# A change to a kernel

A Trainium2 kernel in raw Bass. Each change is traced through the code before it is run; then its result is given, and at the end why.

## The inputs

From the reference program:

~~~python
D_MODEL = 1024
BATCH = 1
SEQ = 512
DEPTH = 2
GRID_W = 64
CTX_LEN = 256
N_MIXERS = 2
N_A_LAYERS = (DEPTH + N_MIXERS - 1) // N_MIXERS
N_B_LAYERS = DEPTH // N_MIXERS
D_RNN = D_MODEL
CONV_W = 4
LRU_BLOCKS = 8
LRU_BLOCK = D_RNN // LRU_BLOCKS
LRU_C = 8.0
MLA_HEADS = 16
QK_NOPE = 64
QK_ROPE = 32
QK_DIM = QK_NOPE + QK_ROPE
V_DIM = 64
Q_LORA = 384
KV_LORA = 256
ROPE_FREQS = QK_ROPE // 4
ROPE_BASE = 10000.0
Q_BLOCK = 128
ATTN_SCALE = QK_DIM ** -0.5
N_EXPERTS = 16
D_EXPERT = 1024
CAPACITY_FACTOR = 2
EPS = 1e-6
kernel_name = "hybrid_rglru_mla_ecmoe_dit"
_drawn_inputs = setup_inputs
def setup_inputs(seed: int = 0) -> dict:
    key = jax.random.key(seed)
    ks = jax.random.split(key, 32)
    f32 = jnp.float32
    nrm = lambda k, shape, s: jax.random.normal(k, shape, f32) * s
    a0 = jax.random.uniform(ks[12], (N_A_LAYERS, 2, D_RNN), f32, 0.9, 0.999)
    return {
        "x": nrm(ks[0], (BATCH, SEQ, D_MODEL), 1.0),
        "c": nrm(ks[1], (BATCH, D_MODEL), 1.0),
        "ctx": nrm(ks[2], (BATCH, CTX_LEN, D_MODEL), 1.0),
        "c_ctx": nrm(ks[3], (D_MODEL,), 1.0),
        "ada_w": nrm(ks[4], (DEPTH, D_MODEL, 6 * D_MODEL), 0.5 * D_MODEL ** -0.5),
        "ada_b": nrm(ks[5], (DEPTH, 6 * D_MODEL), 0.01),
        "norm_mix": 1.0 + nrm(ks[6], (DEPTH, D_MODEL), 0.01),
        "norm_ffn": 1.0 + nrm(ks[7], (DEPTH, D_MODEL), 0.01),
        "norm_final": 1.0 + nrm(ks[8], (D_MODEL,), 0.01),
        "lru_w_in": nrm(ks[9], (N_A_LAYERS, D_MODEL, 2 * D_RNN), D_MODEL ** -0.5),
        "lru_conv_w": nrm(ks[10], (N_A_LAYERS, CONV_W, D_RNN), CONV_W ** -0.5),
        "lru_conv_b": nrm(ks[11], (N_A_LAYERS, D_RNN), 0.01),
        "lru_gate_w": nrm(ks[13], (N_A_LAYERS, 2, 2, LRU_BLOCKS, LRU_BLOCK, LRU_BLOCK), LRU_BLOCK ** -0.5),
        "lru_gate_b": nrm(ks[14], (N_A_LAYERS, 2, 2, D_RNN), 0.01),
        "lru_lambda": jnp.log(a0) - jnp.log1p(-a0),
        "lru_w_out": nrm(ks[15], (N_A_LAYERS, D_RNN, D_MODEL), D_RNN ** -0.5),
        "mla_w_in": nrm(ks[16], (N_B_LAYERS, D_MODEL, Q_LORA + KV_LORA + QK_ROPE), D_MODEL ** -0.5),
        "mla_q_norm": 1.0 + nrm(ks[17], (N_B_LAYERS, Q_LORA), 0.01),
        "mla_kv_norm": 1.0 + nrm(ks[18], (N_B_LAYERS, KV_LORA), 0.01),
        "mla_w_uq": nrm(ks[19], (N_B_LAYERS, Q_LORA, MLA_HEADS * QK_DIM), Q_LORA ** -0.5),
        "mla_w_ukv": nrm(ks[20], (N_B_LAYERS, KV_LORA, MLA_HEADS * (QK_NOPE + V_DIM)), KV_LORA ** -0.5),
        "mla_w_o": nrm(ks[21], (N_B_LAYERS, MLA_HEADS * V_DIM, D_MODEL), (MLA_HEADS * V_DIM) ** -0.5),
        "moe_router": nrm(ks[22], (DEPTH, D_MODEL, N_EXPERTS), D_MODEL ** -0.5),
        "moe_w_up": nrm(ks[23], (DEPTH, N_EXPERTS, D_MODEL, 2 * D_EXPERT), D_MODEL ** -0.5),
        "moe_w_down": nrm(ks[24], (DEPTH, N_EXPERTS, D_EXPERT, D_MODEL), D_EXPERT ** -0.5),
    }
def setup_inputs(seed=0):
    import zlib
    import numpy as np
    out = dict(_drawn_inputs(seed))
    spreads = {}
    factors = {'ctx': 2.748,
     'ada_b': 3.467,
     'norm_mix': 8.0,
     'norm_ffn': 8.0,
     'norm_final': 36.629,
     'lru_conv_b': 5.348,
     'lru_gate_b': 8.0,
     'mla_q_norm': 22.359,
     'mla_kv_norm': 24.216}
    for name, (base, spread) in spreads.items():
        noise = np.random.default_rng([zlib.crc32(name.encode()), seed]).standard_normal(out[name].shape)
        drawn = base * np.exp(spread * noise) if base else spread * noise
        out[name] = __import__('jax').numpy.asarray(drawn.astype(out[name].dtype))
    for name, factor in factors.items():
        out[name] = (out[name] * factor).astype(out[name].dtype)
    return out
~~~

## The kernel

This version passes the check below. Parts that the changes do not touch are left out, as marked.

~~~python
from contextlib import ExitStack
import numpy as np
import concourse.bass as bass
from concourse import mybir
ALU = mybir.AluOpType
ACT = mybir.ActivationFunctionType
F32 = mybir.dt.float32
F32R = mybir.dt.float32r
U32 = mybir.dt.uint32
AX_X = mybir.AxisListType.X
P = 128
RING = 8
BANK = 512
EPS = 1e-6
LRU_C = 8.0
# ... lines 16 to 20 left out
    def step(self, ins):
        self.n = self.n + 1
        ins.then_inc(self.sem, 1)
        self.eng.wait_ge(self.sem, self.n)
def build(nc, x, c, ctx, c_ctx, ada_w, ada_b, norm_mix, norm_ffn, norm_final, lru_w_in, lru_conv_w, lru_conv_b,
          lru_gate_w, lru_gate_b, lru_lambda, lru_w_out, mla_w_in, mla_q_norm, mla_kv_norm, mla_w_uq, mla_w_ukv,
          mla_w_o, moe_router, moe_w_up, moe_w_down, rope, out):
    TL, D = x.shape[1], x.shape[2]
    TC = ctx.shape[1]
    T = TL + TC
    KD = D // P
    TLT, TT = TL // P, T // P
    L, E = moe_router.shape[0], moe_router.shape[2]
    F = moe_w_down.shape[2]
    CAPL, CAPC = 2 * TL // E, 2 * TC // E
# ... lines 36 to 38 left out
    ROPE = mla_w_in.shape[2] - QL - KVL
    H = 16
    NOPE = mla_w_uq.shape[2] // H - ROPE
    QK = NOPE + ROPE
# ... lines 43 to 46 left out
    KQ, KKV = QL // P, KVL // P
    FQ = ROPE // 4
    SCALE = float(QK) ** -0.5
    CONV = lru_conv_w.shape[1]
    MODW = 2 * D
    MZ = QL + KVL + ROPE
# ... lines 53 to 56 left out
    normed = nc.dram_tensor("normed", [T, D], F32).ap()
    NCH = 21
    EARLY = (14, 15, 16, 17, 18, 19, 20)
# ... lines 60 to 68 stand in the diff
            slot_turns[slot] += 1
    blocks = [("u", 0), ("u", 1)]
    for n in range(KD):
# ... lines 72 to 75 left out
    def in_name(p):
        kind, n = blocks[p]
        return ("lru_in", n // 2 + (KD // 2 if kind == "u" else 0))
    SIDE = [(1, 0, 4), (1, 4, 8), (2, 0, 3), (2, 3, 6), (2, 6, 8), (3, 0, 3), (3, 3, 6), (3, 6, 8)]
    plan = [("in", 0), ("in", 1)]
    for n in range(KD):
# ... lines 82 to 90 left out
        if k1 == KD:
            plan.append(("turn", g))
        if n + 2 < KD:
            plan.append(("in", at_block["u", n + 2]))
    def plan_chunk(item):
        return {"in": lambda: in_name(item[1]), "gate": lambda: ("gate", item[2]), "ada": lambda: item, "turn": lambda: None}[item[0]]()
# ... lines 97 to 102 stand in the diff
        if name is not None and name not in place:
            slot = min(range(RING), key=lambda q: free_at[q])
            assert free_at[slot] < i
            chunk(name, slot)
            free_at[slot] = last_use[name]
    for j in range(4):
        slot = min(range(RING), key=lambda q: free_at[q])
        chunk(("lru_out", j), slot)
        free_at[slot] = len(plan) + j
    Y_SLOT = min(range(RING), key=lambda q: free_at[q])
    opened([Y_SLOT])
    free_at[Y_SLOT] = len(plan) + 4 + KD
    for k in range(KD):
        slot = min([q for q in range(RING) if q != Y_SLOT], key=lambda q: free_at[q])
        chunk(("ada", 4, k), slot)
        free_at[slot] = len(plan) + 4 + k
# ... lines 119 to 148 left out
    for slot in range(NCH):
        free_at[slot] = now + (2 if slot < 4 or slot in WO_SLOTS else 0 if slot < RING else 1 if slot in EARLY else 3)
    now += 4
    queue(expert_order(1), range(NCH))
    with ExitStack() as es:
        def sb(name, shape, dt=F32, st=es):
            return st.enter_context(nc.sbuf_tensor("sb_" + name, shape, dt))
        def sem(name):
            return es.enter_context(nc.semaphore(name))
        wide = es.enter_context(nc.psum_tensor("wide", [P, 4, BANK], F32))
        duo = es.enter_context(nc.psum_tensor("duo", [P, 2, BANK], F32))
# ... lines 160 to 169 left out
        pA = sb("pA", [P, 48])
        pB = sb("pB", [P, 96])
        modc = [sb("modc0", [P, 96]), sb("modc1", [P, 96])]
        cols = sb("cols", [P, 14, KD])
# ... lines 174 to 179 left out
        lam = sb("lam", [P, 8, 16])
# ... lines 181 to 186 left out
        st, (rowsA, rowsB) = phase(("rowsA", [P, P], F32), ("rowsB", [P, P], F32))
# ... lines 188 to 244 left out
        st, (xg, xT, sg, sg_c, hid, hid_c, hidT, hidT_c, ye, yc, yd, mod_a, mod_b, gffn, ring_x, modbias, silu_c) = phase(
            ("xg", [P, D], F32), ("xT", [P, KD, CAP[0]], F32), ("sg", [P, BANK], F32), ("sg_c", [P, BANK], F32),
            ("hid", [P, BANK], F32), ("hid_c", [P, BANK], F32), ("hidT", [P, 4, P], F32), ("hidT_c", [P, 4, 2 * CAPC], F32),
            ("ye", [P, D], F32), ("yc", [P, D], F32), ("yd", [P, BANK], F32), ("mod_a", [P, KD, CAP[0]], F32),
            ("mod_b", [P, KD, CAP[0]], F32), ("gffn", [P, D], F32),
            ("ring_x", [P, NCH - RING, 2048], F32), ("modbias", [P, 2, BANK], F32), ("silu_c", [P, KD, 32], F32))
# ... lines 251 to 265 left out
        landed = [sem(f"landed{s}") for s in range(NCH)]
        used = [sem(f"used{s}") for s in range(NCH)]
        s_const, s_parA, s_parB, s_router = [sem(n) for n in ("s_const", "s_parA", "s_parB", "s_router")]
        s_partr, s_pcol, s_silu_c = [sem(n) for n in ("s_partr", "s_pcol", "s_silu_c")]
        s_modev, s_modst, s_modtr, s_modcol = [sem(n) for n in ("s_modev", "s_modst", "s_modtr", "s_modcol")]
        s_bias = [sem("s_bias0"), sem("s_bias1")]
        s_x0 = [sem(f"s_x0{t}") for t in range(TT)]
        s_x = [sem(f"s_x{t}") for t in range(TT)]
        s_rms, s_xn, s_xtr, s_hTa, s_hTd = [sem(n) for n in ("s_rms", "s_xn", "s_xtr", "s_hTa", "s_hTd")]
# ... lines 275 to 309 left out
        s_dve, s_act = sem("s_dve"), sem("s_act")
        s_dloop = sem("s_dloop")
        NCONST = 16
        def ring_at(name):
            return chunk_at(place[name][0])
# ... lines 315 to 318 left out
        B_CONV, B_CB, B_GB, B_LAM = 0, CONV * KD, CONV * KD + KD, CONV * KD + KD + 4 * KD
        B_QN = B_LAM + 2 * KD
        B_KVN = B_QN + KQ
        NB = B_KVN + KKV
# ... lines 323 to 338 left out
        def out_w(lay, k):
            name = ("w_o" if lay else "lru_out", k // 2)
            half = slice((k % 2) * D, (k % 2 + 1) * D)
# ... lines 342 to 368 left out
        def turn_angles(eng, dst, src, n, t, done=None):
# ... lines 370 to 384 left out
        def cq_lo(k, t):
            at = t * KQ + k
# ... lines 387 to 390 left out
        def kv_w(g, k, part):
            cols_ = slice(g * BANK, (g + 1) * BANK)
            slot = place["ukv", k][0]
            at = slice(NOPE * part, NOPE * part + NOPE)
# ... lines 395 to 398 left out
        def mod_bank(i):
            return duo[:, 1, :] if i <= 3 else wide[:, 1, :] if i == 4 else wide[:, 3, :]
# ... lines 401 to 408 left out
        def unit(u):
            (pair, t), hh = divmod(u // 2, TLT), u % 2
            return 2 * pair + hh, t, pair, hh
        def in_weights(p):
            return ring_at(in_name(p)).rearrange("p (k n) -> p k n", k=KD)[:, :, (blocks[p][1] % 2) * P:(blocks[p][1] % 2 + 1) * P]
        def seg(a, i):
            return a[:, 0:TL] if i == 0 else a[:, TL:T]
# ... lines 416 to 427 stand in the diff
            def load(name, slot, before):
                if before >= 1:
                    sp.wait_ge(used[slot], before)
                dst = chunk_at(slot)
# ... lines 432 to 437 stand in the diff
                elif name[0] == "gate":
                    dst = dst.rearrange("p (n j) -> p n j", j=P)
                    src = lru_gate_w[0, name[1]].rearrange("g n k j -> k (g n) j")
                elif name[0] in ("lru_out", "w_o"):
                    dst = dst.rearrange("p (k n) -> p k n", k=2)
                    src = (lru_w_out if name[0] == "lru_out" else mla_w_o)[0]
                    src = src.rearrange("(k p) n -> p k n", p=P)[:, 2 * name[1]:2 * name[1] + 2, :]
                elif name[0] == "mla_in":
                    k0, k1 = MLA_K[name[1]]
                    dst = dst[:, 0:(k1 - k0) * MZ].rearrange("p (k n) -> p k n", n=MZ)
                    src = mla_w_in[0].rearrange("(k p) n -> p k n", p=P)[:, k0:k1, :]
                elif name[0] == "uq":
                    dst, src = dst[:, 0:H * QK], mla_w_uq[0, name[1] * P:(name[1] + 1) * P, :]
                elif name[0] == "ukv":
                    src = mla_w_ukv[0, name[1] * P:(name[1] + 1) * P, :]
                elif name[0] == "up":
                    src = moe_w_up[name[1], name[2], name[3] * P:(name[3] + 1) * P, :]
                elif name[0] == "down":
                    src = moe_w_down[name[1]].rearrange("e (c p r) n -> e c p (r n)", p=P, r=2)[name[2], name[3]]
                sp.dma_start(dst, src).then_inc(landed[slot], 16)
            def load_bias(i):
                lay, g = divmod(i, 3)
                if i == 0:
# ... lines 461 to 467 stand in the diff
            direct = set(range(RING, NCH)) - set(EARLY)
            def left_slot(slot):
                if slot == RING:
                    sp.wait_ge(s_o[1], TLT)
                elif slot == 10:
                    sp.wait_ge(s_nst[1], 16)
                elif slot == 11:
                    sp.wait_ge(s_nst[1], 48)
                    sp.wait_ge(s_xtr, 2 * (N0[3] + 3))
                elif slot == 12:
                    sp.wait_ge(s_nst[1], 64)
                    sp.wait_ge(s_log, LG0[1] + TLT)
            for name, slot, before in chunks:
                if name == ("up", 0, 0, 4):
                    sp.wait_ge(s_gath, 16)
                if name == ("down", 1, 0, 3):
                    sp.wait_ge(s_gath, 16 * E + 16)
                if name == ("uq", 0):
# ... lines 486 to 492 stand in the diff
                    left_slot(slot)
                load(name, slot, before)
                if name == ("ada", 3, 0):
                    for lay in range(L):
                        sp.dma_start(router[:, lay, :, 0:E], moe_router[lay].rearrange("(k p) e -> p k e", p=P)).then_inc(s_router, 16)
            for t in range(TLT):
                if t < 2:
                    sp.wait_ge(s_finp, t + 1)
                else:
                    sp.wait_ge(s_fin, t + 1)
                sp.dma_start(out_d[t * P:(t + 1) * P, :], xo[:, t, :]).then_inc(s_out, 16)
            sp.wait_ge(s_out, 16 * TLT)
        @block.tensor
        def _(pe):
            mm = nc.tensor.matmul
            def arrived(name):
                slot, n, _ = place[name]
                pe.wait_ge(landed[slot], 16 * n)
            def turn(dst, src, plain=False):
                n = src.shape[0]
                if plain:
                    return mm(dst, src, ident[0:n, 0:n], start=True, stop=True)
                return nc.tensor.transpose(dst, src, ident[0:n, 0:n])
            def idle_products(bank, n):
                for _ in range(n):
                    mm(bank[:, 0:P], ident[:], ident[:], start=True, stop=True)
# ... lines 519 to 525 stand in the diff
                    ins = mm(mod_bank(i)[32 * n:32 * n + 32, :], silu_c[:, k, :], w[:, n * BANK:(n + 1) * BANK],
                             start=k == 0, stop=k == KD - 1)
                    if n < len(owed):
# ... lines 529 to 537 stand in the diff
                pe.wait_ge(s_xn, N0[s] + t + 1)
                for half, s_ev in ((0, s_hTa), (1, s_hTd)):
                    if t >= 1:
                        pe.wait_ge(s_ev, N0[s] + t)
                    for k in range(4):
                        f = (4 * half + k) * P
                        ins = turn(turned[:, half, k * P:(k + 1) * P], stages[s]["xn"][:, t, f:f + P])
# ... lines 545 to 548 left out
            pe.wait_ge(s_parA, 64)
            turn(turned[:, 0, 0:48], rowsA[0:48, :]).then_inc(s_partr, 1)
            pe.wait_ge(s_parB, 96)
            turn(wide[:, 3, 0:NB], rowsB[0:NB, :]).then_inc(s_partr, 1)
            pe.wait_ge(s_silu_c, 1)
            pe.wait_ge(s_pcol, 1)
            for k in range(KD):
# ... lines 556 to 564 stand in the diff
                for n, (w, h) in enumerate(((w_hi0, hT_hi), (w_hi0, hT_lo), (w_lo0, hT_hi))):
                    for i in range(2):
                        ins = mm(banks[i], w[:, p % 2, k, :], seg(h[:, k, :], i),
# ... lines 568 to 571 left out
            def first_blocks(last):
                done = [last]
                for k in range(KD):
                    pe.wait_ge(s_hlo, k + 1)
                    for p in range(2):
                        if k == 0:
                            pe.wait_ge(s_wlo, p + 1)
# ... lines 579 to 584 stand in the diff
                    pe.wait_ge(s_sig, p)
                elif p >= 2:
                    kind, n = blocks[p - 2]
# ... lines 588 to 592 left out
            def gates(n, d):
# ... lines 594 to 607 left out
                mm(i_lat, w[:, KD + n, :], seg(xc, 0), start=True, stop=True).then_inc(s_gmm, 1)
# ... lines 609 to 627 left out
            def out_project(lay, s, names):
# ... lines 629 to 652 left out
                def product(t, k0, k1):
# ... lines 654 to 658 left out
                    for k in range(k0, k1):
# ... lines 660 to 664 left out
                        if t == n_t - 1 and k % 2 and k < KD - 1:
                            ins.then_inc(used[place[names[k // 2]][0]], 1)
                    if k1 == KD:
                        ins.then_inc(s_o[lay], 1)
                def logit_products(t):
                    pe.wait_ge(s_hTa, N0[s] + t + 1)
# ... lines 671 to 678 left out
                def turn_logits(t):
# ... lines 680 to 682 left out
                    turn(duo[:, 1, 0:P], logit_parts[:]).then_inc(s_logt, 1)
                first_two()
                product(2, 0, 4)
                turn_tile(s, 0)
# ... lines 687 to 693 stand in the diff
                product(3, 0, KD)
                turn_tile(s, 2)
                logit_products(1)
# ... lines 697 to 748 left out
            def experts(lay):
# ... lines 750 to 760 left out
                def add_rows(p, t, halves=(0, 1)):
                    if t == 0 and halves[0] == 0:
                        pe.wait_ge(s_ylo, p + 1)
                    for n in halves:
# ... lines 765 to 767 left out
                        half = slice(n * BANK, (n + 1) * BANK)
                        mm(wide[:, 2 + n, :], pick[:, t * P:(t + 1) * P], ye_hi[:, half], start=True, stop=False)
                        mm(wide[:, 2 + n, :], pick[:, t * P:(t + 1) * P], ye_lo[:, half], start=False, stop=True).then_inc(s_acc, 1)
                def up(e, first):
# ... lines 772 to 775 left out
                    for group in range(0, KD, KD):
                        for k in range(group, group + KD):
                            arrived(("up", lay, e, k))
                            w = ring_at(("up", lay, e, k))
                            for s in range(2):
                                for n in range(2):
                                    at = (2 * s + n) * BANK
# ... lines 783 to 789 left out
                        if lay == 0:
                            for k in range(group, group + KD):
# ... lines 792 to 795 left out
                                ins.then_inc(used[place["up", lay, e, k][0]], 1)
                def turn_hid(e, parts):
                    banks = duo if lay == 0 and e == 0 else turned
                    pe.wait_ge(s_hid, done + e + 1)
                    if banks is turned:
                        pe.wait_ge(s_xgT, 2 * done + parts)
                    if lay == 0:
                        for kk in range(4):
                            at = 2 * P * (kk // 2) + kk % 2
                            turn(banks[:, 1, kk * P:(kk + 1) * P], hid_c[:, at:at + 2 * P - 1:2])
                    for kk in range(4):
                        at = 2 * P * (kk // 2) + kk % 2
# ... lines 808 to 815 left out
                def down(e):
# ... lines 817 to 822 left out
                    for h in range(2):
                        for c in (2 * h, 2 * h + 1):
# ... lines 825 to 830 left out
                            if lay == 1:
                                ins.then_inc(used[place["down", lay, e, c][0]], 1)
                                if e >= 2 and e % 2 == 0 and e < E - 2:
                                    add_rows(e // 2 - 1, c)
                    if lay == 0:
                        for c in range(4):
                            w = ring_at(("down", lay, e, c)).rearrange("p (r n) -> p r n", r=2)
                            for r in range(2):
                                for n in range(2):
                                    at = (2 * r + n) * CAPC
                                    ins = mm(both[at:at + CAPC, :], hidT_c[:, 2 * (c % 2) + r, c // 2 * CAPC:(c // 2 + 1) * CAPC],
                                             w[:, r, n * BANK:(n + 1) * BANK], start=c == 0, stop=c == 3)
# ... lines 843 to 849 stand in the diff
                    turn_rows(1, None)
                    idle_products(wide[:, 3, :], 8)
                turn_hid(0, 4 if lay == 0 else 2)
# ... lines 853 to 876 left out
            idle_products(duo[:, 0, :], 7)
            for step in range(TT + 1):
                if step < TT:
                    t = step
                    if t >= 2:
# ... lines 882 to 888 stand in the diff
                    for k in range(KD):
                        if t == 0:
                            pe.wait_ge(s_wlo, MLA_W0 + k + 1)
# ... lines 892 to 897 left out
                        if t == TT - 1 and k in (2, 5):
                            ins.then_inc(used[place[("mla_in", k // 3)][0]], 1)
# ... lines 900 to 902 left out
                if step >= 1:
# ... lines 904 to 911 left out
                    for k in range(KKV):
                        ins = turn(duo[:, 1, k * P:(k + 1) * P], cqn[:, t % 2, QL + k * P:QL + (k + 1) * P])
                        if step == TT and k == 0:
                            ins.then_inc(used[place[("mla_in", 2)][0]], 1)
# ... lines 916 to 921 left out
            for g in range(NG):
                def k_project(j):
# ... lines 924 to 928 left out
                    for k in range(KKV):
# ... lines 930 to 933 left out
                        if g == NG - 1 and j == TLT - 2 and k == 0:
                            ins.then_inc(used[place["uq", KQ - 1][0]], 1)
# ... lines 936 to 1047 left out
        def _(act):
# ... lines 1049 to 1058 left out
                x_ready(act, s, t)
                chain.step(fn(stages[s]["xn"][:, t, :], stages[s]["x"][:, t, :], ACT.Square, accum_out=stat[:, 0, t:t + 1]))
                fn(stat[:, 1, t:t + 1], stat[:, 0, t:t + 1], ACT.Sqrt, bias=eps[:, 0:1], scale=1.0 / D).then_inc(s_rms, 1)
# ... lines 1062 to 1073 stand in the diff
            def plain(t):
                act.wait_ge(s_xtr, 2 * t + 1)
                fn(areaL[:, 0:4, t * P:(t + 1) * P], turned[:, 0, :].rearrange("p (k n) -> p k n", k=4), ACT.Copy).then_inc(s_hTa, 1)
# ... lines 1077 to 1081 left out
            def in_hi(p):
                slot, n, _ = place[in_name(p)]
                act.wait_ge(landed[slot], 16 * n)
                if p >= 2:
                    act.wait_ge(s_z, p - 1)
                fn(w_hi0[:, p % 2], in_weights(p), ACT.Copy).then_inc(s_whi, 1)
            act.wait_ge(s_pcol, 3)
            fn(lam[:, 1, :], lam[:, 0, :], ACT.Exp, scale=-1.0).then_inc(s_silu_c, 1)
            act.wait_ge(s_hTd, TT)
            for k in range(KD):
                if k == 0:
# ... lines 1093 to 1098 stand in the diff
                chain.step(ins)
                fn(seg(areaL[:, k, :], 1), seg(areaL[:, k, :], 1), ACT.Identity,
                   bias=cols[:, 8, k:k + 1], scale=cols[:, 1, k:k + 1]).then_inc(s_hhi, 1)
# ... lines 1102 to 1111 left out
            act.wait_ge(s_pcol, 2)
            centre(0)
            in_hi(2)
            for n in range(KD):
# ... lines 1116 to 1131 left out
                act.wait_ge(s_pcol, 4)
                for d in range(2):
                    u, at = 2 * n + d, d * KD + n
# ... lines 1135 to 1137 left out
                    fn(SQ[:, u % 2, :], RT[:, u % 3, :], ACT.Exp, scale=lam[:, 5, at:at + 1]).then_inc(s_tanh, 1)
                for d in range(2):
                    u, at = 2 * n + d, d * KD + n
# ... lines 1141 to 1219 left out
            def experts(lay):
                M = CAP[lay]
                done = lay * E
                def silu(e):
                    slot, _, n = place["up", lay, e, KD - 1]
                    act.wait_ge(used[slot], n)
# ... lines 1226 to 1235 left out
                def output_rows(e):
                    slot, _, n = place["down", lay, e, 3]
                    act.wait_ge(used[slot], n)
# ... lines 1239 to 1266 left out
                hidden(E - 1)
                if lay == 0:
                    output_rows(E - 2)
# ... lines 1270 to 1276 stand in the diff
                act.wait_ge(landed[slot], 16 * n)
                fn(hi, w, ACT.Copy).then_inc(s_whi, 1)
            def mla_rows(t):
                modulate(2, t)
                h, hi, _ = mla_lhs(t)
                act.wait_ge(s_hTa, N0[2] + t + 1)
                act.wait_ge(s_hTd, N0[2] + t + 1)
                fn(hi, h, ACT.Copy).then_inc(s_hhi, 1)
            def query_weights_hi(g, k):
                if g == 0:
                    slot, n, _ = place["uq", k]
                    act.wait_ge(landed[slot], 16 * n)
# ... lines 1289 to 1292 left out
            def key_value_weights_hi(g, k):
                if g == 0:
                    slot, n, _ = place["ukv", k]
                    act.wait_ge(landed[slot], 16 * n)
# ... lines 1297 to 1406 left out
        def _(dve):
# ... lines 1408 to 1410 left out
            def mark(s_, n):
                v.memset(marks[:, marked[0]:marked[0] + 1], 1.0).then_inc(s_, n)
                marked[0] += 1
# ... lines 1414 to 1425 left out
            def ada_read(i):
                name = ("ada", i, KD - 1)
                dve.wait_ge(used[place[name][0]], place[name][2])
                dve.wait_ge(s_bias[i % 2], 32 * (i // 2 + 1))
                v.tensor_tensor(modbias[:, i % 2, :], mod_bank(i), modbias[:, i % 2, :], ALU.add).then_inc(s_modev, 1)
            def columns(a, scale, shift, gain):
                chain.step(v.scalar_tensor_tensor(cols[:, a, :], scale, 1.0, gain, ALU.add, ALU.mult))
# ... lines 1433 to 1446 stand in the diff
                    for v_ in range(1 if s == 3 else 2):
                        at = v_ * 48 + (3 * KD if is_ffn else 0)
                        columns(2 * s + v_, mc[:, at + KD:at + 2 * KD], mc[:, at:at + KD], gain)
                mark(s_modcol, 1)
            dve.wait_ge(s_const, NCONST)
            dve.wait_ge(s_partr, 1)
            v.tensor_copy(pA[:], turned[:, 0, 0:48]).then_inc(s_pcol, 1)
            dve.wait_ge(s_pcol, 1)
# ... lines 1455 to 1495 stand in the diff
                v.tensor_tensor(hT_lo[:, k, :], areaL[:, k, :], hT_hi[:, k, :].bitcast(F32), ALU.subtract).then_inc(s_hlo, 1)
            def convolve(n):
                b = 2 * (at_block["u", n] % 2)
                xc, u = XC[:, n % 2, :], [wide[:, b, :], wide[:, b + 1, 0:TC]]
                tap = lambda j: pB[:, B_CONV + j * KD + n:B_CONV + j * KD + n + 1]
# ... lines 1501 to 1510 left out
            def scans(n, d):
# ... lines 1512 to 1515 left out
                if d == 0:
                    chain.step(v.tensor_tensor_scan(h[:, TL:T], a[:, TL:T], x_in[:, TL:T], 0.0, ALU.mult, ALU.add))
                    chain.step(v.tensor_tensor_scan(h[:, 0:TL], a[:, 0:TL], x_in[:, 0:TL], h[:, T - 1:T], ALU.mult, ALU.add))
                else:
# ... lines 1520 to 1525 stand in the diff
                if n + 1 < KD:
                    convolve(n + 1)
# ... lines 1528 to 1533 left out
                for d in range(2):
                    u = 2 * n + d
                    dve.wait_ge(s_tanh, u + 1)
                    v.scalar_tensor_tensor(XT[:, u % 3, :], SQ[:, u % 2, :], 1.0, XT[:, u % 3, :], ALU.add, ALU.mult).then_inc(s_v, 1)
# ... lines 1538 to 1560 left out
            def residual(lay, s, t):
# ... lines 1562 to 1570 left out
                v.tensor_tensor(stages[s]["x"][:, t, :], stages[s]["x"][:, t, :], o, ALU.add).then_inc(s_x1, 1)
# ... lines 1572 to 1578 left out
            def added(i, t, n, bank):
                half = slice(n * BANK, (n + 1) * BANK)
# ... lines 1581 to 1612 left out
            def sort_round(r, rows):
                at = slice(8 * r, 8 * r + 8)
# ... lines 1615 to 1655 left out
            def experts(lay):
# ... lines 1657 to 1680 left out
                def output_rows(e):
# ... lines 1682 to 1685 left out
                    if lay == 1:
                        own = slice(e % 2 * CAPL, (e % 2 + 1) * CAPL)
                        for n in (1, 0):
                            src, half = slice(n * CAPL, (n + 1) * CAPL), slice(n * BANK, (n + 1) * BANK)
# ... lines 1690 to 1874 left out
            for g in range(NG):
                def q_tile(g, t):
# ... lines 1877 to 1884 left out
                    for o, (_, a_, b_, op) in enumerate(rest):
                        for pair in range(2):
                            heads = slice(2 * pair, 2 * pair + 2)
                            half = q_tok[:, pair, 1:3, 0:ROPE].rearrange("p b (a h f) -> p b a h f", a=2, h=2)[:, :, :, o, :]
# ... lines 1889 to 1976 left out
        def _(pool):
# ... lines 1978 to 1991 left out
            g_.memset(silu_c[:], 0.0).then_inc(s_const, 1)
# ... lines 1993 to 1996 left out
            g_.memset(modbias[:], 0.0).then_inc(s_const, 1)
# ... lines 1998 to 2000 left out
            for dst, src in (
                (rowsB[B_CONV:B_CB], lru_conv_w.rearrange("a w (k q) -> (a w k) q", q=P)),
                (rowsB[B_CB:B_GB], lru_conv_b.rearrange("a (k q) -> (a k) q", q=P)),
                (rowsB[B_GB:B_LAM], lru_gate_b.rearrange("a d g (k q) -> (a d g k) q", q=P)),
                (rowsB[B_LAM:B_QN], lru_lambda.rearrange("a d (k q) -> (a d k) q", q=P)),
                (rowsB[B_QN:B_KVN], mla_q_norm.rearrange("a (k q) -> (a k) q", q=P)),
                (rowsB[B_KVN:NB], mla_kv_norm.rearrange("a (k q) -> (a k) q", q=P)),
            ):
# ... lines 2009 to 2015 stand in the diff
                pool.wait_ge(s_modst, 32 * (i + 1))
            for i in range(4):
                mod_store(i)
            pool.wait_ge(s_z, 2 * KD)
            for t in range(TT):
                src = x_d[t * P:(t + 1) * P, :] if t < TLT else ctx_d[(t - TLT) * P:(t - TLT + 1) * P, :]
                pool.dma_start(stages[1]["x"][:, t, :], src).then_inc(s_x[t], 16)
            for v_ in range(2):
                pool.dma_start(gmix[:, v_, :], mods[0, v_:v_ + 1, 2 * D:3 * D].to_broadcast([P, D])).then_inc(s_bcast[0], 16)
# ... lines 2025 to 2039 left out
            def experts(lay):
# ... lines 2041 to 2043 left out
                def gains():
                    for v_, lo, hi in ((0, 0, CAPL), (1, CAPL, M)):
                        pool.dma_start(gffn[lo:hi, :], mods[0, v_:v_ + 1, 5 * D:6 * D].to_broadcast([hi - lo, D])).then_inc(s_scat, 16)
# ... lines 2047 to 2125 left out
~~~

## The check

Each version is built for the chip and then run in the instruction-level simulator with its race detector on. The run must end, and the outputs must be finite and agree with the reference within bounds. A version can fail by a data race, a semaphore race, a deadlock, NaN or inf, wrong values, a read of memory that it has not written, or a refusal by the build. The simulator fills memory that was never written with NaN and refuses most reads of bytes that still belong to an earlier tile. The race detector takes semaphore waits and drains, with what follows from them, as order. Queue order serves between TensorE's matmuls and transposes, except in the row-tile case below; on another engine it does not order a compute instruction's write after an earlier compute instruction's read, whatever the distance. It also counts as data races, when nothing orders them, two engines on one PSUM bank and 32-partition quadrant, reads included; two matmuls from different row tiles of one tiling mode into one bank and quadrant; and two Pool instructions in which different Q7 cores both read or both write the same 16 partitions, the cores being counted from each operand's start partition. A wait on an engine's compute instruction covers its earlier compute instructions. Most reads of SBUF or PSUM bytes last written under another tensor's name are refused, padding included.

## Change 1, to the kernel above

~~~diff
--- before.py
+++ after.py
@@ -60,9 +60,10 @@
     chunks, slot_loads, slot_turns = [], [0] * NCH, [0] * NCH
     place = {}
     def chunk(name, slot):
-        place[name] = (slot, slot_loads[slot] + 1, slot_turns[slot] + 1)
+        parts = 2 if name[0:2] == ("ada", 0) else 1
+        place[name] = (slot, slot_loads[slot] + parts, slot_turns[slot] + 1)
         chunks.append((name, slot, slot_turns[slot]))
-        slot_loads[slot] += 1
+        slot_loads[slot] += parts
         slot_turns[slot] += 1
     def opened(slots):
         for slot in slots:
@@ -97,6 +98,9 @@
     last_use = {plan_chunk(item): i for i, item in enumerate(plan)}
     free_at = [k - KD for k in range(RING)]
     for k in range(KD):
+        if k == KD // 2:
+            chunk(in_name(0), 0)
+            free_at[0] = last_use[in_name(0)]
         chunk(("ada", 0, k), k)
     for i, item in enumerate(plan):
         name = plan_chunk(item)
@@ -416,12 +420,6 @@
         block = es.enter_context(nc.Block())
         @block.sync
         def _(sp):
-            for dst, src in (
-                (rowsA[0:8], c.rearrange("b (k q) -> (b k) q", q=P)), (rowsA[8:16], c_ctx.rearrange("(k q) -> k q", q=P)),
-                (rowsA[16:32], norm_mix.rearrange("l (k q) -> (l k) q", q=P)),
-                (rowsA[32:48], norm_ffn.rearrange("l (k q) -> (l k) q", q=P)),
-            ):
-                sp.dma_start(dst, src).then_inc(s_parA, 16)
             for t in range(TT):
                 src = x_d[t * P:(t + 1) * P, :] if t < TLT else ctx_d[(t - TLT) * P:(t - TLT + 1) * P, :]
                 sp.dma_start(stages[0]["x"][:, t, :], src).then_inc(s_x0[t], 16)
@@ -432,6 +430,12 @@
                 if name[0] == "ada":
                     lay, g = divmod(name[1], 3)
                     src = ada_w[lay, name[2] * P:(name[2] + 1) * P, g * MODW:(g + 1) * MODW]
+                    if name[1] == 0:
+                        h, j = divmod(name[2], KD // 2)
+                        for q in range(2):
+                            src = ada_w[0, (2 * j + q) * P:(2 * j + q + 1) * P, 0:MODW].rearrange("p (s h c) -> h p s c", s=2, h=2)[h]
+                            sp.dma_start(dst[:, q * D:(q + 1) * D].rearrange("p (s c) -> p s c", s=2), src).then_inc(landed[slot], 16)
+                        return
                 elif name[0] == "lru_in":
                     dst = dst.rearrange("p (k n) -> p k n", k=KD)
                     src = lru_w_in[0].rearrange("(k p) n -> p k n", p=P)[:, :, name[1] * 256:(name[1] + 1) * 256]
@@ -461,7 +465,7 @@
                     sp.wait_ge(s_const, NCONST)
                 if i >= 2:
                     sp.wait_ge(s_modst, 32 * (i - 1))
-                    sp.wait_ge(s_modtr, i - 1)
+                    sp.wait_ge(s_modtr, i)
                 for v_ in range(2):
                     sp.dma_start(modbias[v_:P:32, i % 2, :],
                                  ada_b[lay, g * MODW:(g + 1) * MODW].rearrange("(n f) -> n f", f=BANK)).then_inc(s_bias[i % 2], 16)
@@ -486,7 +490,7 @@
                     sp.wait_ge(s_scat, 32 + 16 * E)
                     for t in range(TT):
                         sp.dma_start(x_b[:, t, :], stream[t * P:(t + 1) * P, :]).then_inc(s_x0[t], 16)
-                if name[0] == "ada" and name[2] == KD - 1:
+                if name[0] == "ada" and name[2] == (KD - 1 if name[1] else 2):
                     load_bias(name[1])
                 if name[0] in ("up", "down") and name[1] == 1 and slot in direct:
                     direct.remove(slot)
@@ -519,7 +523,7 @@
             def ada_chunk(i, k, *owed):
                 owed = [d for d in owed if d is not None]
                 if i >= 1 and k == 0:
-                    pe.wait_ge(s_modcol, i)
+                    pe.wait_ge(s_modcol, i + 1)
                 arrived(("ada", i, k))
                 w = ring_at(("ada", i, k))
                 for n in range(4):
@@ -529,9 +533,26 @@
                         ins.then_inc(owed[n], 1)
                 ins.then_inc(used[place[("ada", i, k)][0]], 1)
             def turn_mods(i):
-                pe.wait_ge(s_modev, i + 1)
+                pe.wait_ge(s_modev, i + 2)
                 for j in range(4):
                     ins = turn(mod_bank(i)[:, j * P:(j + 1) * P], modbias[:, i % 2, j * P:(j + 1) * P])
+                ins.then_inc(s_modtr, 1)
+            def first_mods(k):
+                h, j = divmod(k, KD // 2)
+                arrived(("ada", 0, k))
+                w = ring_at(("ada", 0, k)).rearrange("p (q s c) -> p q s c", q=2, s=2)
+                for q in range(2):
+                    for i in range(2):
+                        n = 2 * i + h
+                        ins = mm(mod_bank(0)[32 * n:32 * n + 32, :], silu_c[:, 2 * j + q, :], w[:, q, i, :],
+                                 start=j == 0 and q == 0, stop=j == KD // 2 - 1 and q == 1)
+                ins.then_inc(used[place[("ada", 0, k)][0]], 1)
+            def turn_first_mods(h):
+                pe.wait_ge(s_modev, h + 1)
+                if h:
+                    pe.wait_ge(s_modcol, h)
+                for j in range(4):
+                    ins = turn(duo[:, 0, j * P:(j + 1) * P], modbias[:, 0, j * P:(j + 1) * P])
                 ins.then_inc(s_modtr, 1)
             def turn_tile(s, t, *owed):
                 owed = list(owed)
@@ -556,9 +577,11 @@
                 if k < TT // 2:
                     turn_tile(0, 2 * k)
                     turn_tile(0, 2 * k + 1)
-                ada_chunk(0, k)
-            turn_mods(0)
-            idle_products(duo[:, 0, :], 12)
+                if k < 4:
+                    first_mods(k)
+            turn_first_mods(0)
+            first_mods(4)
+            first_mods(5)
             pe.wait_ge(s_pcol, 2)
             def in_products(p, k, done):
                 banks = in_banks(p)
@@ -579,6 +602,10 @@
                         ins = in_products(p, k, done if p else [])
                         if k == KD - 1:
                             ins.then_inc(s_z, 1)
+                    if k < 2:
+                        first_mods(6 + k)
+                    if k == 2:
+                        turn_first_mods(1)
             def in_project(p, *done):
                 done = [d for d in done if d is not None]
                 if p == 2 * KD - 1:
@@ -687,7 +714,7 @@
                 product(2, 4, KD)
                 turn_tile(s, 1)
                 if lay == 0:
-                    pe.wait_ge(s_modcol, 4)
+                    pe.wait_ge(s_modcol, 5)
                 else:
                     pe.wait_ge(s_OT, 2 * NG + 2)
                 logit_products(0)
@@ -843,7 +870,7 @@
                             ins.then_inc(used[place["down", lay, e, c][0]], 1)
                 turn_rows(0, None)
                 if lay == 0:
-                    pe.wait_ge(s_modcol, 5)
+                    pe.wait_ge(s_modcol, 6)
                 idle_products(wide[:, 3, :], 9 if lay == 0 else 6)
                 up(0, True)
                 if lay == 0:
@@ -882,7 +909,7 @@
                         pe.wait_ge(s_cqn, t - 1)
                     else:
                         pe.wait_ge(s_ye[0], E + 1)
-                        pe.wait_ge(s_modcol, 6)
+                        pe.wait_ge(s_modcol, 7)
                     pe.wait_ge(s_hlo, MLA_L0 + t + 1)
                     b = 2 * (t % 2)
                     _, lhs_hi, lhs_lo = mla_lhs(t)
@@ -1062,12 +1089,18 @@
             def modulate(s, t):
                 a = 2 * s + (0 if t < TLT else 1)
                 if t == 0:
-                    act.wait_ge(s_modcol, (1, 3, 4, 6)[s])
+                    act.wait_ge(s_modcol, (2, 4, 5, 7)[s])
                 act.wait_ge(s_xtr, 2 * (N0[s] + t) + 1)
                 for k in range(4):
                     ins = fn(stages[s]["hT"][:, k, hT_at(s, t)], turned[:, 0, k * P:(k + 1) * P], ACT.Identity,
                              bias=cols[:, 7 + a, k:k + 1], scale=cols[:, a, k:k + 1])
                 ins.then_inc(s_hTa, 1)
+            for dst, src in (
+                (rowsA[0:8], c.rearrange("b (k q) -> (b k) q", q=P)), (rowsA[8:16], c_ctx.rearrange("(k q) -> k q", q=P)),
+                (rowsA[16:32], norm_mix.rearrange("l (k q) -> (l k) q", q=P)),
+                (rowsA[32:48], norm_ffn.rearrange("l (k q) -> (l k) q", q=P)),
+            ):
+                act.dma_start(dst, src).then_inc(s_parA, 16)
             act.wait_ge(s_const, NCONST)
             act.wait_ge(s_pcol, 1)
             fn(silu_c[:, :, 0:2].rearrange("p k v -> p v k"), pA[:, 0:16].rearrange("p (v k) -> p v k", v=2), ACT.Silu).then_inc(s_silu_c, 1)
@@ -1093,6 +1126,8 @@
                     in_hi(0)
                     in_hi(1)
                     act.wait_ge(s_modcol, 1)
+                if k == KD // 2:
+                    act.wait_ge(s_modcol, 2)
                 for i in range(2):
                     ins = fn(seg(hT_hi[:, k, :], i), seg(areaL[:, k, :], i), ACT.Identity,
                              bias=cols[:, 7 + i, k:k + 1], scale=cols[:, i, k:k + 1])
@@ -1270,7 +1305,7 @@
                     output_rows(E - 1)
             norm_and_logits(0)
             experts(0)
-            act.wait_ge(s_modev, 6)
+            act.wait_ge(s_modev, 7)
             for k in range(KD):
                 w, hi, _ = mla_w(k)
                 slot, n, _ = place["mla_in", [j for j, (a, b) in enumerate(MLA_K) if a <= k < b][0]]
@@ -1433,14 +1468,14 @@
                 chain.step(v.tensor_copy(cols[:, 7 + a, :], shift))
             def mod_columns(i):
                 lay, g = divmod(i, 3)
-                dve.wait_ge(s_modtr, i + 1)
+                dve.wait_ge(s_modtr, i + 2)
                 mc = modc[lay]
                 for v_ in range(2):
                     at = v_ * 48 + 16 * g
                     chain.step(v.tensor_copy(
                         mc[:, at:at + 16].rearrange("p (n j) -> p n j", n=4),
                         mod_bank(i).rearrange("p (j n w) -> p n j w", j=4, n=4)[:, :, :, v_]))
-                s = {0: 0, 2: 1, 3: 2, 5: 3}.get(i)
+                s = {2: 1, 3: 2, 5: 3}.get(i)
                 if s is not None:
                     is_ffn = s % 2
                     gain = pA[:, 16 + 16 * is_ffn + lay * KD:16 + 16 * is_ffn + (lay + 1) * KD]
@@ -1455,41 +1490,53 @@
             def plain(t):
                 dve.wait_ge(s_xtr, 2 * t + 2)
                 v.tensor_copy(areaL[:, 4:8, t * P:(t + 1) * P], turned[:, 1, :].rearrange("p (k n) -> p k n", k=4)).then_inc(s_hTd, 1)
+            lm = pB[:, B_LAM:B_LAM + 16]
             for t in range(TT + 1):
                 if t < TT:
                     normed_tile(0, t)
                 if t >= 1:
                     plain(t - 1)
-            dve.wait_ge(s_partr, 2)
-            v.tensor_copy(pB[:, 0:NB], wide[:, 3, 0:NB]).then_inc(s_pcol, 1)
-            dve.wait_ge(s_pcol, 2)
-            lm = pB[:, B_LAM:B_LAM + 16]
-            chain.step(v.tensor_scalar(lam[:, 4, :], lm, -1.0, None, ALU.mult))
-            v.tensor_tensor(lam[:, 0, :], lm, lam[:, 4, :], ALU.max).then_inc(s_pcol, 1)
-            dve.wait_ge(s_silu_c, 2)
-            e_, s_, s2, acc = lam[:, 1, :], lam[:, 5, :], lam[:, 6, :], lam[:, 7, :]
-            chain.step(v.tensor_scalar(acc, e_, 2.0, None, ALU.add))
-            chain.step(v.reciprocal(s2, acc))
-            chain.step(v.tensor_tensor(s_, e_, s2, ALU.mult))
-            chain.step(v.tensor_tensor(s2, s_, s_, ALU.mult))
-            chain.step(v.tensor_scalar(acc, s2, 2.0 / 17, 2.0 / 15, ALU.mult, ALU.add))
-            for odd in (13, 11, 9, 7, 5, 3, 1):
-                chain.step(v.tensor_tensor(acc, acc, s2, ALU.mult))
-                chain.step(v.tensor_scalar(acc, acc, 2.0 / odd, None, ALU.add))
-            chain.step(v.tensor_tensor(acc, acc, s_, ALU.mult))
-            chain.step(v.scalar_tensor_tensor(acc, lam[:, 4, :], 0.0, acc, ALU.max, ALU.add))
-            v.tensor_scalar(lam[:, 2, :], acc, -LRU_C, None, ALU.mult)
-            v.tensor_scalar(lam[:, 5, :], acc, -2.0 * LRU_C, None, ALU.mult)
-            v.tensor_scalar(lam[:, 3, :], acc, LRU_C, None, ALU.mult).then_inc(s_pcol, 1)
+                if t == 3:
+                    dve.wait_ge(s_partr, 2)
+                    v.tensor_copy(pB[:, 0:NB], wide[:, 3, 0:NB]).then_inc(s_pcol, 1)
+                    dve.wait_ge(s_pcol, 2)
+                    chain.step(v.tensor_scalar(lam[:, 4, :], lm, -1.0, None, ALU.mult))
+                    v.tensor_tensor(lam[:, 0, :], lm, lam[:, 4, :], ALU.max).then_inc(s_pcol, 1)
+            def read_first_mods(h):
+                name = ("ada", 0, 4 * h + 3)
+                dve.wait_ge(used[place[name][0]], place[name][2])
+                dve.wait_ge(s_bias[0], 32)
+                for i in range(2):
+                    n = slice(32 * (2 * i + h), 32 * (2 * i + h) + 32)
+                    ins = v.tensor_tensor(modbias[n, 0, :], mod_bank(0)[n, :], modbias[n, 0, :], ALU.add)
+                ins.then_inc(s_modev, 1)
+            def first_columns(h):
+                dve.wait_ge(s_modtr, h + 1)
+                half = slice(4 * h, 4 * h + 4)
+                for v_ in range(2):
+                    at = v_ * 48
+                    chain.step(v.tensor_copy(
+                        modc[0][:, at:at + 16].rearrange("p (s h j) -> p h s j", s=2, h=2)[:, h],
+                        duo[:, 0, :].rearrange("p (j s h w) -> p h s j w", j=4, s=2, h=2)[:, h, :, :, v_]))
+                for v_ in range(2):
+                    at = v_ * 48 + 4 * h
+                    v.tensor_copy(cols[:, 7 + v_, half], modc[0][:, at:at + 4])
+                    ins = v.scalar_tensor_tensor(cols[:, v_, half], modc[0][:, at + KD:at + KD + 4], 1.0, pA[:, 16 + 4 * h:20 + 4 * h],
+                                                 ALU.add, ALU.mult)
+                chain.step(ins)
+                mark(s_modcol, 1)
             def in_lo(p):
                 dve.wait_ge(s_whi, p + 1)
                 v.tensor_tensor(w_lo0[:, p % 2], in_weights(p), w_hi0[:, p % 2].bitcast(F32), ALU.subtract).then_inc(s_wlo, 1)
-            ada_read(0)
-            mod_columns(0)
+            read_first_mods(0)
+            first_columns(0)
             in_lo(0)
             in_lo(1)
             dve.wait_ge(s_hTa, TT)
             for k in range(KD):
+                if k == KD // 2:
+                    read_first_mods(1)
+                    first_columns(1)
                 dve.wait_ge(s_hhi, k + 1)
                 chain.step(v.tensor_scalar(seg(areaL[:, k, :], 0), seg(areaL[:, k, :], 0), cols[:, 0, k:k + 1], cols[:, 7, k:k + 1],
                                            ALU.mult, ALU.add))
@@ -1520,6 +1567,21 @@
                     back = lambda ap, i: seg(ap, i)[:, ::-1]
                     chain.step(v.tensor_tensor_scan(back(h, 1), back(a, 1), back(x_in, 1), 0.0, ALU.mult, ALU.add))
                     chain.step(v.tensor_tensor_scan(back(h, 0), back(a, 0), back(x_in, 0), h[:, TL:TL + 1], ALU.mult, ALU.add))
+            dve.wait_ge(s_silu_c, 2)
+            e_, s_, s2, acc = lam[:, 1, :], lam[:, 5, :], lam[:, 6, :], lam[:, 7, :]
+            chain.step(v.tensor_scalar(acc, e_, 2.0, None, ALU.add))
+            chain.step(v.reciprocal(s2, acc))
+            chain.step(v.tensor_tensor(s_, e_, s2, ALU.mult))
+            chain.step(v.tensor_tensor(s2, s_, s_, ALU.mult))
+            chain.step(v.tensor_scalar(acc, s2, 2.0 / 17, 2.0 / 15, ALU.mult, ALU.add))
+            for odd in (13, 11, 9, 7, 5, 3, 1):
+                chain.step(v.tensor_tensor(acc, acc, s2, ALU.mult))
+                chain.step(v.tensor_scalar(acc, acc, 2.0 / odd, None, ALU.add))
+            chain.step(v.tensor_tensor(acc, acc, s_, ALU.mult))
+            chain.step(v.scalar_tensor_tensor(acc, lam[:, 4, :], 0.0, acc, ALU.max, ALU.add))
+            v.tensor_scalar(lam[:, 2, :], acc, -LRU_C, None, ALU.mult)
+            v.tensor_scalar(lam[:, 5, :], acc, -2.0 * LRU_C, None, ALU.mult)
+            v.tensor_scalar(lam[:, 3, :], acc, LRU_C, None, ALU.mult).then_inc(s_pcol, 1)
             convolve(0)
             in_lo(2)
             for n in range(KD):
@@ -2009,7 +2071,7 @@
                 pool.dma_start(dst, src).then_inc(s_parB, 16)
             def mod_store(i):
                 lay, g = divmod(i, 3)
-                pool.wait_ge(s_modev, i + 1)
+                pool.wait_ge(s_modev, i + 2)
                 for v_ in range(2):
                     pool.dma_start(mods[lay, v_, g * MODW:(g + 1) * MODW].rearrange("(n f) -> n f", f=BANK),
                                    modbias[v_:P:32, i % 2, :]).then_inc(s_modst, 16)
~~~

### Trace

1. Hunks in order.
 - `chunk`: `parts` is 2 for `("ada", 0, k)`, so landed counts grow by 2 and turns by 1.
 - Plan: `in_name(0)` goes into slot 0 between group-0 chunks 3 and 4.
 - SP: the rowsA loads leave, and group-0 chunks become two DMAs of half the columns for two k-tiles.
 - `load_bias`: the `s_modtr` wait becomes `i`, and bias 0 loads at chunk 2.
 - PE: `ada_chunk` and `turn_mods` shift by one. `first_mods` and `turn_first_mods` are new (duo banks 1 and 0). Twelve idle products leave.
 - `s_modcol` waits become 5, 6, 7 on PE and (2, 4, 5, 7) on ACT. ACT issues the rowsA DMAs and waits for 2 at k=4. `s_modev` 6 becomes 7.
 - DVE: `mod_columns` shifts, the pB copy moves to t==3, `read_first_mods` and `first_columns` are new, and the lambda chain moves after the first k loop.
 - Pool: `mod_store` waits for `i + 2`.

2. Slots. `free_at` starts at -8..-1. Formerly `in_name(0)` took slot 0 at i=0. Blocks 0 and 1 are `("u",0)`, `("u",1)`, both named `("lru_in",4)`, so `free_at[0]` becomes 1, and the plan loop skips the name as already placed. The next pick is slot 1 at -7, so slot choice does not change and `assert free_at[slot] < i` sees the same numbers.

3. Landed counts. Chunk `("ada",0,0)` gets place (0, 2, 1), so `arrived` waits for 32, which only both DMAs complete. `("lru_in",4)` gets (0, 3, 2), waiting for 48, and is issued after `used[0] >= 1`, by which time PE has seen 32. Can one DMA's partial count pass a wait? Each wait asks for the full total, so partial increments cannot meet it.

4. DMA shapes. `ada_w[0, 128 rows, 0:2048]` rearranged with s=2, h=2 gives c=512, and `[h]` leaves [128, 2, 512]. The destination `dst[:, q*D:(q+1)*D]` split by s=2 is [128, 2, 512]. For k=5, h=1, j=1: k-tiles 2 and 3, column blocks 1 and 3. `first_mods(5)` reads `silu_c[:, 2 * j + q, :]` (2, 3) and `w[:, q, i, :]` into n = 2i+1 = 1, 3. These agree. Both halves cover k-tiles 0 to 7.

5. Accumulation. Half 0 starts quadrants 0 and 2 at k=0, q=0, half 1 quadrants 1 and 3 at k=4, q=0. The Trainium skill's PSUM page says a first matmul clears bits in the bank over the quadrants it writes only, so the half-1 starts spare half 0. Each group stops at j=3, q=1.

6. Does PE collide with DVE in duo bank 1? `first_mods(4)` writes quadrants 1 and 3 while `read_first_mods(0)` may still be reading. The reads are `mod_bank(0)[n, :]` with n = 0:32 and 64:96, so the quadrants differ. In fact `turn_first_mods(0)` has already waited for `s_modev >= 1`, so they are ordered as well. The operands are one PSUM and one SBUF input, both at the same start partition, with fp32 output in SBUF.

7. `modbias`. Half-0 turning reads all 128 partitions, quadrants 1 and 3 holding bias only. The Pool memset precedes the bias DMA through `s_const`, and DVE waits `s_bias[0] >= 32` before `s_modev` 1, so every byte is written. DVE's half-1 write comes after `first_columns(0)` waited for `s_modtr >= 1`, so PE's read is finished.

8. Duo bank 0. Turn 0 gives modtr 1, DVE reads it, then marks modcol 1. Turn 1 waits `s_modcol >= 1`, so the overwrite is ordered. The next PE writer is not printed; a gate product on channel block 0 needs `convolve(0)`, which DVE issues after `first_columns(1)`, but the gates' waits are left out.

9. Column mapping. Turned column is 32n+v with n = 2s+h, and "(j s h w)" is 4·2·2·32 = 512. The destination is column 8s+4h+j of 16, shift at 0..7 and scale at 8..15. For h=1, shift 4..7 feeds `cols[:, 7 + v_, 4:8]` and scale 12..15 with `pA[:, 20:24]` feeds `cols[:, v_, 4:8]`. This equals the old `columns` result. `chain.step` stands after each copy and after the last column write, covering the previous ones.

10. Deadlock in the interleave? ACT and DVE produce k=0..3 with modcol 1. PE k=0 then `first_mods(6)`, k=1 then `first_mods(7)`, k=2 then `turn_first_mods(1)`, waiting modev 2. DVE after k=3 waits `used[7] >= 1`, already given after k=1, and gives modev 2. PE turns, modtr 2, DVE gives modcol 2, which ACT at k=4 awaits. PE had needed only `s_hlo` 3. It progresses.

11. SP order. Loading `in_name(0)` waits for `used[0] >= 1` from `first_mods(0)`, needing chunk 0, issued before. Chunks 4 to 7 have `before` 0. Later loads into slots 6 and 7 wait for PE inside `first_blocks`, which needs `in_name(0)` and chunks 6 and 7, all issued before. `load_bias(0)` waits for constants produced by Pool. No loop closes.

12. Counts. After group i: `s_modev`, `s_modtr`, `s_modcol` are i+2. `ada_chunk(1,0)` waits modcol 2, so both DVE reads of duo bank 1 are over. `turn_mods(1)` waits modev 3. `load_bias(2)` overwrites index 0: needs modtr 2 and modst 32, and the store waited modev 2. PE's 4, 5, 6 become 5, 6, 7, and ACT's (1,3,4,6) become (2,4,5,7). All match; waits in left-out lines cannot be checked.

13. pB and lambda. PE turns rowsB before the tile turns, so DVE at t==3 waits for `s_partr` 2 without a loop. The copy still gives pcol 2 before `in_products` may write wide bank 3. `lam[:, 0]` gives pcol 3, ACT's Exp gives `s_silu_c` 2, and DVE consumes it after the k loop, giving pcol 4. ACT's pcol 4 wait lies in its later n loop, and before it `centre(0)` needs only 2. The moved `s_silu_c` wait covered ACT's Exp output `lam[:, 1]`, first read after the wait in its new place. `lam[:, 5]` is rewritten after chained steps.

14. ACT's rowsA DMAs go to tensors nobody touched before, with `s_parA` 64 awaited by PE. SP no longer counts there.

15. `mark` runs once more overall, using one more column of `marks`. Its width is left out, so an overflow cannot be shown or excluded.

16. Weighing: no printed line yields a fault. The riskiest new access is the second turn into duo bank 0 against DVE's read, closed by `pe.wait_ge(s_modcol, h)`. Remaining doubt is the width of `marks` and unseen count waits. The forecast is that the version passes.

Verdict before the run: it passes the check (chance of passing: 82 in 100).

### Result

The version failed with a data race.

~~~text
RaceCondition: Single-core race (core 0)
READ(sb_areaL) without proper synchronization with prior op WRITE(sb_areaL) which is Activation instruction #23, but this READ is only synchronized with Activation instructions through #22.
Prior Instruction I-9200 : ACT Activation wait:S[s_xtr]>=11 out=[dt.float32@sb_areaL_set+640:[[6144, 128], [768, 4], [1, 128]]] in=[dt.float32@turned_set:[[1024, 128], [1, 512]], 0, 1, 0] func=ActivationFunctionType.Copy  update:S[s_hTa]++1
Current Instruction I-9210 : ACT Activation out=[dt.float32r@sb_hT_hi_set+512:[[6144, 128], [1, 256]]] in=[dt.float32@sb_areaL_set+512:[[6144, 128], [1, 256]], dt.float32@sb_cols_set+64:[[112, 128], [1, 1]], dt.float32@sb_cols_set+8:[[112, 128], [1, 1]], 0] func=ActivationFunctionType.Identity  update:S[s_act]++1
~~~

## Trying a fix

The message pairs ACT's Copy of `plain(5)` (`s_xtr` 11 = 2*5+1), which writes `areaL` rows 0 to 3, columns 640:768, with ACT's own Identity read of row 0, columns 512:768, at k=0, i=1. The read knows ACT only through #22, and the write is #23. Formerly DVE waited for `s_silu_c` 2, given by ACT's Exp after that Copy, before it marked `s_modcol` 1, so ACT's `s_modcol` wait returned that order. The change moved the `s_silu_c` wait behind the k loop. ACT's `s_hTd` wait covers only DVE's half. Step 13 kept only the wait's cover of `lam[:, 1]`. A repair needs ACT to observe its own last Copy: `s_hTa` reaches TT there. A wait beside `s_hTd` leaves the lambda chain where it was moved. DVE already waits for `s_hTa`, and its own rows are covered by chained steps.

~~~diff
--- before.py
+++ after.py
@@ -1121,4 +1121,5 @@
             act.wait_ge(s_pcol, 3)
             fn(lam[:, 1, :], lam[:, 0, :], ACT.Exp, scale=-1.0).then_inc(s_silu_c, 1)
+            act.wait_ge(s_hTa, TT)
             act.wait_ge(s_hTd, TT)
             for k in range(KD):
~~~

Six `plain` copies raise `s_hTa` to TT before ACT reaches the wait, and the next increments belong to a later stage, so the count is exact and no deadlock arises. The wait covers #23 and everything earlier on ACT, for all four rows and both segments. No memory is added. The remaining risk is a second fault hidden so far, in left-out waits that relied on the moved `s_silu_c` wait or in the width of `marks`. Chance of passing: 82 in 100.

The patched version passed the check.

The run confirms that ACT's own wait closes the reported pair and that no other fault follows in the check; the patched version was not run on a chip. It cures the fault. "covers only DVE's half" is false: through DVE and PE it also carries ACT's first five copies. "before ACT reaches the wait" is not assured, since the wait may hold ACT. It gives up `in_hi(0)` running into the sixth copy; beside `s_modcol` 1 it would also serve.

## Why change 1 failed

The case's rule, taken from the message and the check's text, is that ACT's queue order does not order its read after its own write; a completion wait or a drain must, directly or through another engine. Before the change the cover was only a round trip through DVE.

The Trainium skill's VectorE page says a same-engine read-after-write needs a semaphore and measured stale reads, but also that one intervening DVE op removed them. Here `Exp`, two `in_hi` copies and the i=0 `hT_hi` instruction intervene on ACT, which that measurement does not cover, so it is not shown that a chip would read stale values here.

The trace in hindsight. Step 13 went wrong by what it left out; this sentence is true but incomplete: "The moved `s_silu_c` wait covered ACT's Exp output `lam[:, 1]`". It listed only the data the wait names, although the wait also covered every earlier ACT instruction. Step 10 checked `s_modcol` 1 for deadlock, never for what it proved about `areaL`.

The printed code shows the gap. `s_hTa` waits stand in `turn_tile` (likely at most 5 for t=5, as `N0` is left out) and in DVE after `in_lo(1)`, later than `first_columns(0)`. Following `s_modcol` 1 backwards in the new order reaches `used`, `s_bias` and `s_modtr`, none of which includes the sixth ACT copy. Step 16 therefore was false in "no printed line yields a fault", and it named the wrong riskiest access: duo bank 0 was closed by `s_modcol`, while the `areaL` read was never visited.

To carry over. When a cross-engine wait moves later, list every earlier instruction of the signalling engine that it covered. Then check that each later access on that engine that reached its order through a round trip still has a wait or a drain before it that covers the earlier instruction.
